# A change to a kernel

A Trainium2 kernel in raw Bass. Each change is traced through the code before it is run; then its result is given, and at the end why.

## The inputs

From the reference program:

~~~python
D_MODEL = 1024
BATCH = 1
SEQ = 512
DEPTH = 2
GRID_W = 64
CTX_LEN = 256
N_MIXERS = 4
HEAD_DIM = 64
ATTN_SCALE = HEAD_DIM ** -0.5
ROPE_THETA = 10000.0
NORM_EPS = 1e-6
Q_BLOCK = 128
N_MOD = 6
DA_HEADS = D_MODEL // (2 * HEAD_DIM)
NA_HEADS = D_MODEL // HEAD_DIM
NA_ROWS_MAX = 8
NA_COLS = 16
LRU_WIDTH = D_MODEL
LRU_BLOCK = 256
LRU_BLOCKS = LRU_WIDTH // LRU_BLOCK
LRU_CONV = 4
LRU_C = 8.0
GQA_Q_HEADS = D_MODEL // HEAD_DIM
GQA_KV_HEADS = GQA_Q_HEADS // 4
D_FF = 4 * D_MODEL
N_META = 16
BLOCK = 128
WINDOW = 128
RET_HEADS = 8
RET_QK_DIM = D_MODEL // 16
RET_V_DIM = D_MODEL // 8
ATT_Q_HEADS = 8
ATT_KV_HEADS = 2
ATT_GROUP = ATT_Q_HEADS // ATT_KV_HEADS
ATT_HEAD_DIM = D_MODEL // 16
ROPE_DIM = ATT_HEAD_DIM // 4
ROPE_THETA_2 = 500000.0
XPOS_THETA = 10000.0
D_FF_2 = 4 * D_MODEL
EPS = 1e-6
NEG_INF = -1e30
RET_QK = RET_HEADS * RET_QK_DIM
RET_V = RET_HEADS * RET_V_DIM
ATT_Q = ATT_Q_HEADS * ATT_HEAD_DIM
ATT_KV = ATT_KV_HEADS * ATT_HEAD_DIM
def setup_inputs(seed=0):
    out = dict(first_inputs(seed))
    for name, value in second_inputs(seed + 1).items():
        if name != "x":
            out[name + "_2"] = value
    return out
def setup_inputs(seed=0):
    import zlib
    import numpy as np
    out = dict(_drawn_inputs(seed))
    spreads = {}
    factors = {'norm1_g': 7.991,
     'a_q_norm_g': 8.0,
     'a_k_norm_g': 8.0,
     'a_lambda_q1': 4.96,
     'a_lambda_k1': 7.683,
     'a_lambda_q2': 4.882,
     'a_lambda_k2': 6.884,
     'a_subln_g': 3.7,
     'b_q_norm_g': 8.0,
     'b_k_norm_g': 8.0,
     'b_rpb': 23.563,
     'norm_mix_post_2': 7.536,
     'norm_ff_pre_2': 2.99,
     'norm_ff_post_2': 9.009,
     'attn_sink_2': 8.0}
    for name, (base, spread) in spreads.items():
        noise = np.random.default_rng([zlib.crc32(name.encode()), seed]).standard_normal(out[name].shape)
        drawn = base * np.exp(spread * noise) if base else spread * noise
        out[name] = jnp.asarray(drawn.astype(out[name].dtype))
    for name, factor in factors.items():
        out[name] = (out[name] * factor).astype(out[name].dtype)
    return out
~~~

## The kernel

This version passes the check below. Parts that the changes do not touch are left out, as marked.

~~~python
import itertools
from contextlib import ExitStack
import numpy as np
import concourse.bass as bass
from concourse import mybir
F32 = mybir.dt.float32
F32R = mybir.dt.float32r
ALU = mybir.AluOpType
ACT = mybir.ActivationFunctionType
AX = mybir.AxisListType.X
P = 128
D = 1024
KT = D // P
N_LAT, N_CTX, N_META = 512, 256, 16
N_ALL = N_LAT + N_CTX
N_HYB = N_META + N_LAT
HD = 64
# ... lines 18 to 45 left out
    def then_inc(self, sem, value):
        return self
    def wait_ge(self, sem, value):
        return self
# ... lines 50 to 53 left out
class Signals:
# ... lines 55 to 58 left out
    def tick(self, sem, *events, by=1):
        if sem not in self.sems:
            self.sems[sem] = self.new("s_" + sem)
        self.count[sem] = self.count.get(sem, 0) + by
        here = (self.sems[sem], self.count[sem])
        self.newest[sem.split("_")[0]] = here
        for event in events:
            self.place[event] = here
        return self.sems[sem], by
    def at(self, *event):
        return self.place.get(event, (None, 0))
# ... lines 70 to 75 left out
    def wait_ge(self, sem, value):
        if value > self.passed.get(id(sem), 0):
            self.passed[id(sem)] = value
            self.engine.wait_ge(sem, value)
# ... lines 80 to 150 left out
def paced(side, pieces, turns):
    done = 0
    for i in range(turns):
        if done * turns < (i + 1) * pieces:
            next(side, None)
            done += 1
        yield
    yield from side
# ... lines 159 to 177 left out
def program(nc, t):
    stack = ExitStack()
    with stack:
        base = nc.sbuf_base + (-nc.sbuf_base) % 64
        limit = nc.sbuf_top
        def sb(name, shape, dt, offset):
            size = int(np.prod(shape[1:])) * 4
            assert base + offset + size <= limit, (name, base + offset + size - limit)
            return nc.alloc_sbuf_tensor_at(name, shape, dt, offset=base + offset)
        CH = KT * P * 4
        N_RAW, N_SPLIT, LOOK = 3, 3, 2
# ... lines 189 to 196 left out
        o_lcl = o_scr + 6 * N_ALL * 4
        o_con = o_lcl + 4 * N_HYB * 4
        raw = [sb(f"weight_raw{i}", [P, KT, P], F32, i * CH) for i in range(N_RAW)]
# ... lines 200 to 202 left out
        SCR = sb("scratch", [P, 6, N_ALL], F32, o_scr)
# ... lines 204 to 217 left out
        MOD = [con(f"mod{i}", 96) for i in range(2)]
# ... lines 219 to 233 left out
        def vec(name, j=0, n=1):
            return VEC[:, VEC_COLS[name] + j:VEC_COLS[name] + j + n]
# ... lines 236 to 239 left out
        H_HI = sb("h_hi", [P, KT, N_ALL], F32R, o_h)
        H_LO = sb("h_lo", [P, KT, N_ALL], F32R, o_h + HB)
        OT = sb("attn_out_T", [P, KT, N_ALL], F32, o_r)
        QK = [sb(f"qk{i}", [P, 4, N_ALL], F32, o_r + HB + i * 4 * N_ALL * 4) for i in range(2)]
# ... lines 244 to 249 stand in the diff
        ROW = con("attn_rows", 3 * P)
        WT = con("weights_T", N_ALL)
        RBC = WT[:, 0:N_HYB]
        ON = [ROW[:, P * i:P * i + P] for i in range(2)]
        JUNK = ROW[:, 2 * P:3 * P]
        ATTN = SCR[:, 0:4, :].rearrange("p a b -> p (a b)")
        NS = [[ATTN[:, 512 * (2 * i + s):512 * (2 * i + s) + 512] for s in range(2)] for i in range(2)]
# ... lines 257 to 262 stand in the diff
        OR = sb("retention_out_T", [P, KT, N_HYB], F32, o_r)
        OA = sb("window_out_T", [P, 4, N_HYB], F32, o_r + KT * HYB)
        RQ = sb("ret_q", [P, 2, N_HYB], F32, o_z)
        RK = sb("ret_k", [P, 2, N_HYB], F32, o_z + 2 * HYB)
        RV = [sb(f"ret_v{i}", [P, 5, 256], F32, o_z + 4 * HYB + i * 5120) for i in range(2)]
        DEC = [sb(f"decay{i}", [P, REL_W], F32, o_z + 4 * HYB + 10240 + i * REL_W * 4) for i in range(3)]
        SD = sb("ret_scores", [P, 2, 5, 272], F32, o_scr)
        DEC.append(sb("decay3", [P, REL_W], F32, o_scr + 10 * 272 * 4))
        RSQ = sb("ret_squares", [P, 2, 272], F32, o_scr + 10 * 272 * 4 + REL_W * 4)
        AQ = sb("win_q", [P, 4, N_HYB], F32, o_z)
        AK = sb("win_k", [P, N_HYB], F32, o_z + 4 * HYB)
        AV = sb("win_v", [P, 5, P], F32, o_z + 6 * HYB)
        OR_HI = sb("ret_hi", [P, KT, N_HYB], F32R, o_z)
        OR_LO = sb("ret_lo", [P, KT, N_HYB], F32R, o_z + KT * HYB)
        OA_HI = sb("win_hi", [P, 4, N_HYB], F32R, o_scr)
        OA_LO = sb("win_lo", [P, 4, N_HYB], F32R, o_scr + 4 * HYB)
        TMP = sb("hybrid_tmp", [P, 4, N_HYB], F32, o_lcl)
        MO = sb("mix_out_T", [P, KT, N_HYB], F32, o_h + KT * HYB)
        HYB_HID = [sb(f"hybrid_hidden_{n}", [P, KT, N_HYB], F32R, o_z + i * KT * HYB)
# ... lines 282 to 286 left out
        W_S = SCR[:, :, :].rearrange("p a b -> p (a b)")
        WS = [[W_S[:, 416 * (2 * i + s):416 * (2 * i + s) + 416] for s in range(2)] for i in range(2)]
        WWT = [W_S[:, 1664 + 512 * s:1664 + 512 * s + 512] for s in range(2)]
# ... lines 290 to 294 left out
        signals = Signals(lambda name: stack.enter_context(nc.semaphore(name)))
        tick, at, note = signals.tick, signals.at, signals.note
# ... lines 297 to 299 left out
        TURN = 3
# ... lines 301 to 357 left out
        def x_all(k, n):
            return X[:, k, N_META:N_META + n]
        def x_hyb(k):
            return X[:, k, 0:N_HYB]
# ... lines 362 to 367 stand in the diff
        def heads_cost(layer):
            return 2 * product_cost(q_tokens(layer)) + 2 * product_cost(ALL) + sum(cost_N(6)) + 10.0
        def attention_groups(layer, n, units, heads, side, splits, output):
            tail, side = (), iter(side)
            for g in range(4):
                cost = (layer == 0) * 4 * 1.6
                if g < 3:
                    fill = Fill(3 * n + 1, heads_cost(layer) + cost,
                                beside(heads(g + 1), itertools.islice(side, 4), heads_cost(layer) / 6))
                else:
                    out = KT * product_cost(q_tokens(layer), 6)
                    fill = Fill(3 * n + 1, out + cost, splits(), itertools.islice(side, 1),
                                beside(output(), side, out / 5))
# ... lines 381 to 388 left out
        order, number, split_slot, done_with, bank_of = [], {}, {}, {}, {}
        def view_of(*job):
            return BANK[bank_of[job]]
        def tensor_program(e):
            holder, idle = [None] * 8, list(range(8))
            order.clear()
            def weight(key, split=True):
                n = len(order)
                order.append((key, split))
                number[key] = n
                if split:
                    split_slot[n] = sum(s for _, s in order) - 1
                return n
# ... lines 402 to 468 left out
            def product_N(job, weights, xhi, xlo, tiles, ready, last):
                pair, h, l = weights
                view = take(*job)
                for t_, lo in enumerate(tiles):
                    to = 2 * P * t_
# ... lines 474 to 539 left out
            def modulation(layer, m_from, m_to, by_pairs):
                def turn_rows(m0):
                    view = take("modc", layer, m0)
                    e.wait_ge(*at("rows", layer, m0))
                    for i in range(2):
                        m = e.matmul(view[:, 2 * i:2 * i + 2], ROWS[:, P * i:P * i + P], quarters,
                                     start=True, stop=True)
                    m.then_inc(*tick("pe_mod", ("modq", layer, m0)))
                    close("modc", layer, m0)
                for m0 in range(m_from, m_to, 2):
                    if m0 > m_from and by_pairs:
                        turn_rows(m0 - 2)
                    for i in range(2):
                        if m0 > m_from and i and not by_pairs:
                            turn_rows(m0 - 2)
                        n = weight((f"w_mod{layer}", m0 + i), split=False)
                        w = raw[n % N_RAW]
                        if i == 0:
                            view = take("mod", layer, m0)
                        e.wait_ge(*at("raw", n))
                        for k in range(KT):
                            m = e.matmul(view[32 * (k % 4):32 * (k % 4) + 32, P * i:P * i + P], csp[:, k, :],
                                         w[:, k, :], start=(k < 4), stop=(k >= 4))
                        m.then_inc(*tick("pe_mod", ("modp", layer, m0 + i)))
                        done_with[n] = ("modp", layer, m0 + i)
                        if i:
                            close("mod", layer, m0)
# ... lines 567 to 572 stand in the diff
                    view = take("mod0", k)
                    e.wait_ge(*at("first", k))
                    e.wait_ge(*at("cs"))
                    for i in range(2):
# ... lines 577 to 589 left out
                firsts = [(("qk", 0, 0, 0, kind), weight(("a_w_qkv", KT * kind))) for kind in range(2)]
# ... lines 591 to 679 left out
            def diff_units(g, fill, tail):
                b = g % 2
                def score(i):
# ... lines 683 to 689 left out
                    if qt < 4:
                        both = take("s", 0, g, i, 2)
                        scores(upper, 0, 0, N_LAT).then_inc(*tick("pe_scoreu", ("s", 0, g, i, 0)))
                        scores(both[:, 256:512], 1, N_LAT, N_ALL).then_inc(*tick("pe_scorel", ("half", 0, g, i)))
# ... lines 694 to 696 left out
                        scores(both, 0, N_LAT, N_ALL).then_inc(*tick("pe_scoreu", ("s", 0, g, i, 2)))
# ... lines 698 to 796 left out
            def mlp(name, xhi, xlo, hid, tok, ends, w1, w2, ready, side=()):
                side = iter(side)
# ... lines 799 to 816 left out
            def diffusion_layer(layer, side1, side2):
                attention_layer(layer, side1)
                return mlp(("mlp", layer), H_HI, H_LO, HID, q_tokens(layer), edge(layer), f"w_mlp1_{layer}",
                           f"w_mlp2_{layer}", normed(("n2", layer)), side2)
# ... lines 821 to 828 left out
            def hybrid_layer(layer):
# ... lines 830 to 1001 left out
                for m_ in range(KT - TURN):
                    run(product_T(("mixo", layer, m_), (f"w_mix_o{layer}", m_), OR_HI, OR_LO, tok, mixed))
                name = ("ffn", layer)
                turn(("mix", layer), ("ff", layer),
                     [last_product(("mixo", layer, m_), (f"w_mix_o{layer}", m_), OR_HI, OR_LO, tok, mixed)
                      for m_ in range(KT - TURN, KT)], [("ff", layer)],
                     [(("w1", name, 0, m), (f"w_ff1_{layer}", m), tok) for m in range(TURN)], U_HI, U_LO)
                return mlp(name, U_HI, U_LO, HYB_HID, tok, tok, f"w_ff1_{layer}", f"w_ff2_{layer}",
                           normed(("ff", layer)))
# ... lines 1011 to 1018 stand in the diff
            last = diffusion_layer(1, (), ())
            note("pe", "fence", "hybrid", "pe")
            turn(None, ("pre", 0), last, [("ret", 0)], first_retention(0), U_HI, U_LO)
            last = hybrid_layer(0)
            turn(("post", 0), ("pre", 1), last, [("ret", 1)], first_retention(1), U_HI, U_LO)
            last = hybrid_layer(1)
            turn(("post", 1), None, last, [], [], None, None)
            note("pe", "all", "pe")
        def scalar_program(e):
            split_to = [0]
            def split_ahead(job_weight):
                i, ahead, n = job_weight, LOOK, job_weight
                while ahead and i + 1 < len(order) and i + 1 < n + N_RAW + order[n][1]:
# ... lines 1032 to 1034 left out
            def split_up_to(i):
                while split_to[0] <= i and split_to[0] < len(order):
                    n = split_to[0]
                    split_to[0] += 1
                    if order[n][1]:
                        s = split_slot[n]
                        kt = source(order[n][0]).shape[1] // P
                        e.wait_ge(*at("raw", n))
                        if s >= N_SPLIT:
                            e.wait_ge(*at(*done_with[by_slot[s - N_SPLIT]]))
                        e.activation(whi[s % N_SPLIT][:, 0:kt, :], raw[n % N_RAW][:, 0:kt, :], ACT.Copy).then_inc(
# ... lines 1046 to 1060 left out
            def square(norm, k, span, x, *done):
# ... lines 1062 to 1065 left out
                if k == 0:
                    for s in over:
                        e.wait_ge(*at("stat", before, s))
                    to = SCR[:, 5, lo:hi]
                else:
# ... lines 1071 to 1074 left out
                    to = SCR[:, square_row(norm, k), lo:hi]
                e.activation(to, x[:, lo:hi], ACT.Square).then_inc(*tick("act_norm", ("sq", norm, k, span)))
            def high(norm, k, span, hhi):
                lo, hi = norm_tokens(norm).spans[span]
                if norm[0] in ("ff", "pre"):
                    e.wait_ge(*(at("xm", 1, 3, k, span) if norm == ("pre", 0) else at("px", norm_before[norm], k, span)))
                    e.activation(hhi[:, k, lo:hi], x_hyb(k)[:, lo:hi], ACT.Copy,
                                 scale=vec("ff_pre" if norm[0] == "ff" else "mix_pre", KT * norm[1] + k)).then_inc(
# ... lines 1083 to 1103 left out
            def first_norm():
                norm = ("n1", 0)
                for k in range(KT):
# ... lines 1107 to 1109 left out
                    to = SCR[:, 3 + k % 2, :] if k else SCR[:, 5, :]
                    e.activation(to, x_all(k, N_ALL), ACT.Square).then_inc(
# ... lines 1112 to 1114 left out
                e.activation(LOGD[:, :], vec("decay", 0, 32), ACT.Exp).then_inc(*tick("act_begin", ("decay",)))
                split_up_to(1)
                def high(k):
                    e.wait_ge(*at("nt", norm, k))
                    for s, (a, b) in enumerate(ALL.spans):
                        m = e.activation(H_HI[:, k, a:b], SCR[:, k % 2 * 4, a:b], ACT.Identity, bias=mod(0, 0, k, s))
                    m.then_inc(*tick("act_norm", ("hh", norm, k, 0), ("hh", norm, k, 1)))
                for k in range(KT):
# ... lines 1123 to 1125 left out
                    e.activation(FIRST_ROWS[k % 2], view_of("mod0", k)[:, 0:2 * P], ACT.Copy).then_inc(
                        *tick("act_mod", ("rows0", k)))
# ... lines 1128 to 1131 left out
                high(KT - 1)
            def modulation(layer, m_from, m_to, by_pairs):
                for m0 in range(m_from, m_to, 2):
                    for i in range(2):
# ... lines 1136 to 1145 stand in the diff
                b = g % 2
                before = False
                for hh in range(2):
                    for kind in range(2):
                        def evacuate(span, lo, hi):
# ... lines 1151 to 1155 left out
                            e.activation(QK[b][:, 2 * kind + hh, lo:hi], view[:, 0:hi - lo], ACT.Copy,
                                         scale=vec(gains[kind])).then_inc(
# ... lines 1158 to 1184 left out
            def diff_units(g, fill, tail):
# ... lines 1186 to 1190 left out
                def expo(i):
                    e.wait_ge(*at("max", 0, g, i))
                    e.wait_ge(*(at("w", 0, g, i - 1) if i else at("w", 0, g - 1, 11)))
                    if DIFF[i][1] < 4:
                        for j in range(2):
                            job = ("s", 0, g, i, j)
                            e.activation(SCR[:, j, 0:N_LAT], view_of(*job), ACT.Exp, bias=small(i, 4 + j),
                                         scale=factor(i, j), accum_out=small(i, 6 + j)).then_inc(
# ... lines 1199 to 1204 left out
                    else:
                        for j in range(2):
                            job = ("s", 0, g, i, j)
                            e.activation(SCR[:, j, N_LAT:N_ALL], view_of(*job)[:, 0:256], ACT.Exp, bias=small(i, 4 + j),
                                         scale=factor(i, j), accum_out=small(i, 6 + j)).then_inc(
# ... lines 1210 to 1218 left out
                def values(i):
                    e.wait_ge(*at("o", 0, g, i))
                    e.wait_ge(*(at("rms", 0, g, i - 1) if i else at("rms", 0, g - 1, 11)))
                    e.activation(JUNK, view_of("o", 0, g, i)[:, 0:P], ACT.Square, accum_out=small(i, 14)).then_inc(
# ... lines 1223 to 1234 left out
            def near_units(g, fill, tail):
                def expo(i):
                    for s in range(2):
                        x = NS[i % 2][s]
                        e.wait_ge(*at("max", 1, g, i, s))
                        e.activation(x, x, ACT.Exp, bias=small(i, s), accum_out=small(i, 2 + s)).then_inc(
# ... lines 1241 to 1286 left out
            def mlp(name, hid, tok, ends, w1, w2, finish, side=()):
                side = iter(side)
                a, n = tok.spans[0][0], tok.n
                for q in range(4):
                    for m in range(KT):
                        j = m % 2
                        first = q == 0 and m < TURN
                        split_ahead(number[w1, KT * q + m])
                        for span, (lo, hi) in enumerate((ends if first else tok).spans):
# ... lines 1296 to 1299 left out
                            e.activation(SCR[:, j, lo:hi], view_of(*job)[:, 0:hi - lo], ACT.Relu).then_inc(
# ... lines 1301 to 1303 left out
                        e.activation(hid[0][:, m, a:n], SCR[:, 2 + j, a:n], ACT.Copy).then_inc(
                            *tick("act_mlp", ("mh", name, q, m)))
                        if not first:
                            next(side, None)
                    for m in range(KT if q < 3 else KT - TURN):
                        split_ahead(number[w2, KT * q + m])
                        for span in range(len(tok.spans)):
                            finish(q, m, span)
                        next(side, None)
                run(side)
                split_ahead(number[w2, KT * 4 - TURN])
            def diffusion_layer(layer, side1, side2):
# ... lines 1316 to 1321 stand in the diff
                        for part in range(2):
                            last_tile(m, part)
                mlp(("mlp", layer), HID, q_tokens(layer), edge(layer), f"w_mlp1_{layer}", f"w_mlp2_{layer}", finish,
                    side2)
            def last_tile(m, span):
                square(("pre", 0), m, span, x_hyb(m), "xm", 1, 3, m)
                high(("pre", 0), m, span, U_HI)
            def hybrid_layer(layer):
# ... lines 1330 to 1433 left out
                def expo(i):
                    _, nq, ts, _ = geometry(units[i][1])
                    for s in range(2):
                        x = WS[i % 2][s][0:nq, 0:17 + P * len(ts)]
                        e.wait_ge(*at("max", 2, layer, i, s))
                        e.activation(x, x, ACT.Exp, bias=w_small(i, s, nq), accum_out=w_small(i, 2 + s, nq)).then_inc(
                            *tick("act_attn", ("w", 2, layer, i, s)))
                def turn_weights(i):
# ... lines 1442 to 1444 left out
                    for s in range(2):
                        view, to = view_of("t", 2, layer, i, s), WWT[s]
# ... lines 1447 to 1493 left out
                for m_ in range(KT - TURN):
                    split_ahead(number[w_mo, m_])
                    for span in range(2):
                        mixed(m_, span)
                split_ahead(number[w_mo, KT - TURN])
                turn(("mix", layer), ("ff", layer), TURN, lambda i, span: mixed(KT - TURN + i, span),
                     {i: (w1, i) for i in range(TURN)}, U_HI)
# ... lines 1501 to 1516 left out
                mlp(("ffn", layer), HYB_HID, tok, tok, f"w_ff1_{layer}", f"w_ff2_{layer}", finish, late_squares())
            for s, v in enumerate(("c", "c_ctx")):
                e.wait_ge(*at("vec"))
                e.wait_ge(*at("cs0"))
# ... lines 1521 to 1528 stand in the diff
                 {0: (w, 0), 1: (w, KT), 2: (w, 1)}, H_HI)
            fence("next")
            diffusion_layer(1, (), ())
            fence("hybrid")
            turn(None, ("pre", 0), TURN,
                 lambda i, span: last_tile(m0 + i, span),
                 {0: ("w_in0", 0), 1: ("w_in0", 4), 2: ("w_in0", 8)}, U_HI)
            hybrid_layer(0)
            turn(("post", 0), ("pre", 1), TURN,
                 lambda i, span: square(("post", 0), m0 + i, span, OR[:, m0 + i, :], "ffx", 0, 3, m0 + i),
                 {0: ("w_in1", 0), 1: ("w_in1", 4), 2: ("w_in1", 8)}, U_HI)
            hybrid_layer(1)
            turn(("post", 1), None, TURN,
                 lambda i, span: square(("post", 1), m0 + i, span, OR[:, m0 + i, :], "ffx", 1, 3, m0 + i), {}, None)
            note("act", "all", "act")
        def vector_program(e):
            split_to = [0]
            def split_ahead(n):
                i, ahead, last = n, LOOK, n + N_RAW + order[n][1]
                while ahead and i + 1 < len(order) and i + 1 < last:
# ... lines 1549 to 1614 left out
            def normalise(norm, span):
# ... lines 1616 to 1618 left out
                def low(k):
                    e.wait_ge(*at("hh", norm, k, span))
                    e.scalar_tensor_tensor(
                        out=H_LO[:, k, lo:hi], in0=SCR[:, k % 2, lo:hi],
                        scalar=mod(layer, 0 if name == "n1" else 3, k, s), in1=H_HI[:, k, lo:hi].bitcast(F32),
                        op0=ALU.add, op1=ALU.subtract).then_inc(*tick("dve_norm", ("hl", norm, k, span)))
# ... lines 1625 to 1643 left out
            def post_norm(norm, span, behind):
# ... lines 1645 to 1647 left out
                for k in range(KT):
# ... lines 1649 to 1655 left out
                    if k % 2 == 0:
                        e.wait_ge(*at("pt", norm, k, span))
                        e.tensor_tensor(x, x, tmp, ALU.add).then_inc(*tick("dve_norm", ("px", norm, k, span)))
# ... lines 1659 to 1663 left out
            def turn(post, norm, count, last, splits):
# ... lines 1665 to 1671 left out
                for i in range(count):
# ... lines 1673 to 1675 left out
                    if rows and i == ROWS_AT[count]:
                        next(tiles[0])
                        next(tiles[0])
                    if i in splits and i + 1 < count:
                        split_up_to(number[splits[i]])
                if rows:
                    for _ in range(3):
                        next(tiles[0])
                    mean_square(rows, 1)
                if count - 1 in splits:
                    split_up_to(number[splits[count - 1]])
                run(tiles[0])
                run(tiles[1])
            def modulation(layer, m_from, m_to, by_pairs):
                def add_bias(m0):
                    e.wait_ge(*at("modq", layer, m0))
                    e.tensor_tensor(MOD[layer][:, 2 * m0:2 * m0 + 4].rearrange("p (m s) -> p m s", s=2),
                                    view_of("modc", layer, m0)[:, 0:4].rearrange("p (m s) -> p m s", s=2),
                                    vec("b_mod", 48 * layer + m0, 2).unsqueeze(2).to_broadcast([P, 2, 2]),
                                    ALU.add).then_inc(
                        *tick("dve_mod", ("modd", layer, m0 + 1), ("free", "modc", layer, m0)))
                for m0 in range(m_from, m_to, 2):
                    for i in range(2):
                        if not i and not by_pairs:
                            yield 0.8
                    if m0 > m_from:
# ... lines 1702 to 1707 stand in the diff
                    e.wait_ge(*at("sq", norm, k))
                    e.wait_ge(*at("sum", norm, k - 1))
                    e.tensor_tensor(SCR[:, 5, :], SCR[:, 5, :], SCR[:, 3 + k % 2, :], ALU.add).then_inc(
                        *tick("dve_norm", ("sum", norm, k), ("sum", norm, k, 0), ("sum", norm, k, 1)))
# ... lines 1712 to 1720 left out
                e.tensor_scalar(SUBG[:, :], vec("subln"), 1.0 - LAM_INIT, None, ALU.mult).then_inc(
# ... lines 1722 to 1724 left out
                ms = MOD[0][:, 0:4 * KT].rearrange("p (v k s) -> p v k s", v=2, s=2)
                bias = vec("b_mod", 0, 2 * KT).rearrange("p (v k) -> p v k", v=2)
                def low(k):
                    e.wait_ge(*at("hh", norm, k, 1))
                    for s, (a, b) in enumerate(ALL.spans):
                        m = e.scalar_tensor_tensor(
                            out=H_LO[:, k, a:b], in0=SCR[:, k % 2 * 4, a:b], scalar=mod(0, 0, k, s),
                            in1=H_HI[:, k, a:b].bitcast(F32), op0=ALU.add, op1=ALU.subtract)
                    m.then_inc(*tick("dve_norm", ("hl", norm, k, 0), ("hl", norm, k, 1)))
                for k in range(KT):
                    e.wait_ge(*at("modq0", k))
                    e.tensor_tensor(ms[:, :, k, :], view_of("mod0", k)[:, 256:260].rearrange("p (v s) -> p v s", v=2),
                                    bias[:, :, k:k + 1].to_broadcast([P, 2, 2]), ALU.add).then_inc(
                        *tick("dve_mod", ("modd", 0, k), ("free", "mod0", k)))
                    e.wait_ge(*at("modd", 0, k))
                    e.tensor_scalar(GS[:, 2 * k:2 * k + 2], ms[:, 1, k, :], 1.0, vec("norm1", k), ALU.add,
                                    ALU.mult).then_inc(*tick("dve_mod", ("gs0", k)))
# ... lines 1742 to 1755 left out
            def gain_scale(norm):
# ... lines 1757 to 1760 left out
                e.wait_ge(*at("modd", layer, KT * (v + 1) - 1))
# ... lines 1762 to 1769 left out
            def add_residual(layer, v, k, job, span, a, b, events, *earlier):
                e.wait_ge(*at("modd", layer, KT * v + KT - 1))
                e.wait_ge(*at(*earlier))
                e.wait_ge(*at("prod", *job, span))
                e.scalar_tensor_tensor(out=x_all(k, b)[:, a:b], in0=view_of(*job, span)[:, 0:b - a],
                                       scalar=mod(layer, v, k, stream(a)), in1=x_all(k, b)[:, a:b], op0=ALU.mult,
                                       op1=ALU.add).then_inc(*tick("dve_norm", *events, ("free", *job, span)))
            def project_heads(layer, g, w):
# ... lines 1778 to 1781 left out
                def finish(hh, kind):
                    if layer == 0:
# ... lines 1784 to 1792 left out
                        e.tensor_tensor(xl, r1, r2, ALU.add).then_inc(*tick("dve_proj", ("xr", layer, g, hh, kind)))
# ... lines 1794 to 1834 left out
            def diff_units(g, fill, tail):
# ... lines 1836 to 1856 left out
                def expo(i):
# ... lines 1858 to 1861 left out
                    if qt < 4:
                        sums = small(i, 10, 2)
                        e.tensor_tensor(sums, small(i, 6, 2), small(i, 8, 2), ALU.add).then_inc(
# ... lines 1865 to 1875 left out
                    e.scalar_tensor_tensor(out=SCR[:, 2 + i % 2, k0:N_ALL], in0=SCR[:, 1, k0:N_ALL], scalar=small(i, 15),
                                           in1=SCR[:, 0, k0:N_ALL], op0=ALU.mult, op1=ALU.add).then_inc(
# ... lines 1878 to 1919 left out
            def attention_layer(layer, side):
# ... lines 1921 to 1928 left out
                def split_heads():
                    split_up_to(number[wo6, 0])
# ... lines 1931 to 1940 left out
                attention_groups(layer, count, units, lambda h: project_heads(layer, h, w), side, split_heads, output_part)
# ... lines 1942 to 1944 left out
                split_ahead(number[wo2, 0])
# ... lines 1946 to 1950 left out
                fence("mlp", layer)
            def mlp(name, hid, tok, w1, w2, finish, side=()):
                side = iter(side)
                a, n = tok.spans[0][0], tok.n
# ... lines 1955 to 1960 stand in the diff
                            e.wait_ge(*(at("mh", name, q, m - 2) if m > 1 else at("mh", name, q - 1, KT - 2 + m)))
                            e.wait_ge(*(at("ml", name, q, m - 2) if m > 1 else at("ml", name, q - 1, KT - 2 + m)))
                        e.tensor_tensor(SCR[:, 2 + j, a:n], SCR[:, j, a:n], SCR[:, j, a:n], ALU.mult).then_inc(
                            *tick("dve_mlp", ("msq", name, q, m)))
# ... lines 1965 to 1979 stand in the diff
            def low_parts(*more):
                while split_next:
                    low_part(("pre", 0), *split_next.pop(0))
                split_next.extend(more)
# ... lines 1984 to 1991 left out
            def diffusion_layer(layer, side1, side2):
                attention_layer(layer, side1)
                mlp(("mlp", layer), HID, q_tokens(layer), f"w_mlp1_{layer}", f"w_mlp2_{layer}", mlp_residual(layer),
                    side2)
            def rotate(x, job, sin, j, earlier, cos_part, event, tok):
# ... lines 1997 to 2006 left out
                e.tensor_tensor(x[:, first:], r1[:, first:], r2[:, first:], ALU.add).then_inc(*tick("dve_proj", event))
            def hybrid_layer(layer):
# ... lines 2009 to 2011 left out
                def centre_values(g, part, rows, nj):
# ... lines 2013 to 2021 left out
                    e.tensor_reduce(sums, v, AX, ALU.add).then_inc(*tick("dve_proj", ("rsum", layer, g, part)))
                    e.wait_ge(*at("rsum", layer, g, part))
                    e.scalar_tensor_tensor(
                        out=RV[g % 2][0:rows, 2 * part:2 * part + nj, :].rearrange("p j (s c) -> p (j s) c", s=2),
                        in0=sums.unsqueeze(2).to_broadcast([rows, 2 * nj, P]), scalar=-1.0 / P, in1=v, op0=ALU.mult,
                        op1=ALU.add).then_inc(*tick("dve_proj", ("rvd", layer, g, part), ("free", *job)))
# ... lines 2028 to 2094 left out
                def ret_variance(g, span):
                    rows = tok.rows(span)
                    view = view_of("rst", layer, g, span)[:, 0:6].rearrange("p (s t) -> p s t", s=2)
                    to = ret_var(g, span, 0)
# ... lines 2099 to 2173 left out
                def score(i):
# ... lines 2175 to 2179 left out
                    for s in range(2):
# ... lines 2181 to 2186 left out
                        e.scalar_tensor_tensor(out=x[:, 17:17 + nb], in0=view[0:nq, N_META:N_META + nb], scalar=root,
                                               in1=mask, op0=ALU.mult, op1=ALU.add).then_inc(
# ... lines 2189 to 2222 left out
                for m_ in range(KT):
# ... lines 2224 to 2246 left out
                    e.tensor_tensor(OR[:, m_, first:], TMP[:, j, first:], TMP[:, 2 + j, first:], ALU.add).then_inc(
                        *tick("dve_mix", ("mixed", layer, m_)))
                mixed_low(KT - 1)
                for m_ in range(KT - TURN + 1):
                    split_ahead(number[f"w_mix_o{layer}", m_])
                turn(("mix", layer), ("ff", layer), TURN, nothing, {i: (f"w_ff1_{layer}", i) for i in range(TURN)})
# ... lines 2253 to 2257 left out
            def add_part(layer, q, m, span):
# ... lines 2259 to 2262 left out
                e.tensor_tensor(OR[:, m, lo:hi], view_of(*job)[:, 0:hi - lo], OR[:, m, lo:hi], ALU.add).then_inc(
# ... lines 2264 to 2268 left out
            lam = SCR[:, 0, 0:256].rearrange("p (a c) -> p a c", a=4)
            both = SCR[:, 1, 0:128].rearrange("p (a c) -> p a c", a=2)
            e.wait_ge(*at("lambdas"))
            e.tensor_tensor(both, lam[:, 0::2, :], lam[:, 1::2, :], ALU.mult).then_inc(*tick("dve_begin", ("lam1",)))
# ... lines 2273 to 2280 stand in the diff
            fence("next")
            diffusion_layer(1, (), ())
            fence("hybrid")
            turn(None, ("pre", 0), TURN, lambda i, span: mlp_residual(1)(3, m0 + i, span, HALVES),
# ... lines 2285 to 2287 left out
            turn(("post", 0), ("pre", 1), TURN, lambda i, span: add_part(0, 3, m0 + i, span),
                 {0: ("w_in1", 0), 1: ("w_in1", 4), 2: ("w_in1", 8)})
            hybrid_layer(1)
            turn(("post", 1), None, TURN, lambda i, span: add_part(1, 3, m0 + i, span), {})
            note("dve", "all", "dve")
        def pool_program(e):
# ... lines 2294 to 2297 left out
            def add_square(norm, k, *spans):
                for span in spans:
                    lo, hi = norm_tokens(norm).spans[span]
                    if 0 < k < KT - 1:
                        e.wait_ge(*at("sq", norm, k, span))
                        e.wait_ge(*at("sum", norm, k - 1, span))
                        e.tensor_tensor(SCR[:, 5, lo:hi], SCR[:, 5, lo:hi], SCR[:, square_row(norm, k), lo:hi],
                                        ALU.add).then_inc(
# ... lines 2306 to 2315 left out
            def add_tile(norm, k, span):
# ... lines 2317 to 2319 left out
                e.tensor_tensor(x, x, SCR[:, k % 2, lo:hi], ALU.add).then_inc(
# ... lines 2321 to 2336 left out
            def modulation(m_from, m_to):
                for m0 in range(m_from, m_to, 2):
                    yield 1.6
# ... lines 2340 to 2374 left out
            def diff_units(g, fill, tail):
                def values(i):
                    e.wait_ge(*at("rms", 0, g, i))
                    e.tensor_scalar(small(i, 16), small(i, 14), 1.0 / P, small(i, 13), ALU.mult, ALU.add).then_inc(
# ... lines 2379 to 2385 left out
            def near_units(g, fill, tail):
                def bands(n):
                    for s in range(2):
# ... lines 2389 to 2394 left out
                        e.dma_start(BAND[(n + s) % 8][:, :, :].rearrange("p j r -> p (j r)"),
                                    t["rpb"][3 * h + kind]).then_inc(*tick(f"dma_rpb{s}", ("rpb", n + s), by=16))
                    for s in range(2):
                        x = BAND[(n + s) % 8][:, :, :]
                        e.wait_ge(*at("rpb", n + s))
                        e.tensor_tensor(x, x, outside[kind].unsqueeze(2).to_broadcast([P, 32, 8]), ALU.add).then_inc(
# ... lines 2401 to 2422 left out
            def attention_layer(layer, side):
# ... lines 2424 to 2427 left out
                def output_part():
                    for m in range(KT):
                        for lo, hi in tok.spans:
                            yield from cost_T(hi - lo, 6)
# ... lines 2432 to 2437 stand in the diff
                tok, units = kept(layer), WINDOW[layer]
                fence("ret", layer)
                for i in range(2):
                    m = e.memset(RV[i][:, 4, :], 0.0)
# ... lines 2442 to 2504 left out
                def score(i):
# ... lines 2506 to 2509 left out
                    for s in range(2):
                        if i > 1:
                            e.wait_ge(*at("w", 2, layer, i - 2, s))
                        e.tensor_copy(WS[i % 2][s][0:nq, 0:1], vec("sink", 8 * layer + pr + 4 * s)[0:nq]).then_inc(
# ... lines 2514 to 2527 left out
            e.dma_start(SHARED[:, :], t["con_shared"]).then_inc(*tick("dma_shared", ("shared",), by=16))
            e.dma_start(SCR[:, 0, 0:256], t["lambdas"]).then_inc(*tick("dma_lambdas", ("lambdas",), by=16))
            e.dma_start(X[:, :, 0:N_META], t["meta"]).then_inc(*tick("dma_meta", ("meta",), by=16))
# ... lines 2531 to 2542 left out
            e.dma_start(near, t["con_near"]).then_inc(*tick("dma_table", by=16))
            e.dma_start(TAB[:, :], t["con_hybrid"]).then_inc(*tick("dma_table", ("tables",), by=16))
# ... lines 2545 to 2550 left out
        def sync_program(e):
            e.dma_start(VEC[:, :], t["vec"]).then_inc(*tick("dma_vec", ("vec",), by=16))
            for j in range(KT // 2):
                k = slice(2 * j, 2 * j + 2)
                e.dma_start(X[:, k, N_META:N_META + N_LAT], t["x"][:, k, :]).then_inc(*tick(f"dma_x{j}", by=16))
                e.dma_start(X[:, k, N_META + N_LAT:], t["ctx"][:, k, :]).then_inc(*tick(f"dma_x{j}", ("x", j), by=16))
            def first_weights(*ks):
                for k in ks:
                    for i in range(2):
                        e.dma_start(FIRST[2 * k + i][:, :, :].rearrange("p k c -> p (k c)"),
                                    t["w_mod0"][KT * i + k]).then_inc(*tick(f"dma_first{k}", ("first", k), by=16))
            first_weights(0)
            for n, (key, split) in enumerate(order):
                if n == 2:
                    first_weights(*range(1, KT))
                if n == N_RAW:
                    e.dma_start(LCL[:, 0:1024], t["con_axial"]).then_inc(*tick("dma_axial", ("axial",), by=16))
                src = source(key)
                kt = src.shape[1] // P
                if n >= N_RAW and order[n - N_RAW][1]:
                    e.wait_ge(*at("hi", n - N_RAW))
                    e.wait_ge(*at("lo", n - N_RAW))
                elif n >= N_RAW:
                    e.wait_ge(*at(*done_with[n - N_RAW]))
                e.dma_start(raw[n % N_RAW][:, 0:kt, :].rearrange("p k c -> p (k c)"), src).then_inc(
# ... lines 2576 to 2603 left out
def tiles_of(w):
    k, n = w.shape
    kt = min(k // P, KT)
    w = w.reshape(k // (kt * P), kt, P, n // P, P).transpose(0, 3, 2, 1, 4)
    return np.ascontiguousarray(w.reshape(-1, P, kt * P))
# ... lines 2609 to 2616 left out
def host_vectors(a):
    both = lambda g: np.tile(g.reshape(HD, 1), (2, 1))
# ... lines 2619 to 2624 left out
    return np.ascontiguousarray(np.concatenate(parts, axis=1))
def shape_constants():
# ... lines 2627 to 2653 left out
    ang = ang[:, d // 2].T.astype(f)
# ... lines 2655 to 2666 left out
    return {"con_shared": shared, "con_near": near, "con_axial": np.ascontiguousarray(con_axial),
            "con_hybrid": np.ascontiguousarray(con_hybrid)}
def by_columns(x):
    return np.ascontiguousarray(x.reshape(8, GRID_W, -1).swapaxes(0, 1).reshape(x.shape))
def near_columns():
    q = np.stack([np.arange(16) + 16 * i for i in (0, 1, 3)])
    return q, np.stack([np.arange(32), np.r_[32:40, 8:32], 32 + np.arange(32)])
def layout(a):
    out = shape_constants()
# ... lines 2676 to 2681 stand in the diff
    c, r = np.clip(kc[:, None, :] - qc[:, :, None], -15, 15) + 15, np.arange(8)[None, :] - np.arange(8)[:, None] + 7
    out["rpb"] = np.ascontiguousarray(
        a["b_rpb"][0][:, r[None, None, :, None, :], c[:, :, None, :, None]].reshape(48, P, 256))
    for n in "ab":
        w = a[f"{n}_w_qkv"][0]
        out[f"{n}_w_qkv"] = np.concatenate([tiles_of(w[:, :2 * D]), wide_tiles(w[:, 2 * D:])])
    for n in "ab":
        wo = a[f"{n}_w_o"][0]
        out[f"{n}_w_o6"] = tiles_of(wo[:6 * P])
        out[f"{n}_w_o2"] = np.ascontiguousarray(
# ... lines 2692 to 2698 stand in the diff
        out[f"w_in{i}"] = with_wide(np.concatenate([w[:, :3 * D], w[:, q], w[:, 3 * D + 512:]], axis=1), D, 2 * D)
        out[f"w_ret_o{i}"] = tiles_of(a["w_ret_o_2"][i])
        out[f"w_att_o{i}"] = tiles_of(a["w_att_o_2"][i][side_by_side])
        out[f"w_mix_o{i}"] = tiles_of(a["w_mix_o_2"][i])
        out[f"w_ff1_{i}"] = tiles_of(a["w_ff1_2"][i])
        out[f"w_ff2_{i}"] = tiles_of(a["w_ff2_2"][i])
# ... lines 2705 to 2710 left out
def kernel(**inputs):
# ... lines 2712 to 2718 left out
    return np.ascontiguousarray(got.transpose(2, 1, 0).reshape(1, N_LAT, D))
~~~

## The check

Each version is built for the chip and then run in the instruction-level simulator with its race detector on. The run must end, and the outputs must be finite and agree with the reference within bounds. A version can fail by a data race, a semaphore race, a deadlock, NaN or inf, wrong values, a read of memory that it has not written, or a refusal by the build. The simulator fills memory that was never written with NaN and refuses most reads of bytes that still belong to an earlier tile.

## Change 1, to the kernel above

~~~diff
--- before.py
+++ after.py
@@ -244,6 +244,7 @@
         V = [sb(f"v{i}", [P, 6, 256], F32, o_r + HB + 8 * N_ALL * 4 + i * 6 * 256 * 4) for i in range(2)]
         HID = [sb(f"hidden_{n}", [P, KT, N_ALL], F32R, o_r + i * HB) for i, n in enumerate(("hi", "lo"))]
         LCL = sb("axial_table", [P, 1024], F32, o_lcl)
+        CROWS = sb("vector_rows", [P, 2, D], F32, o_lcl)
         AXC, AXS = LCL[:, 0:512], LCL[:, 512:1024]
         SCR2 = sb("rotate_scratch", [P, 1024], F32, o_lcl + 4096)
         BAND = [sb(f"band{i}", [P, 32, 8], F32, o_lcl + i * 256 * 4) for i in range(8)]
@@ -257,6 +258,7 @@
         NWT = [ATTN[:, 2048 + 512 * s:2560 + 512 * s] for s in range(2)]
         V_EDGE = [QK[i][:, 0:2, N_LAT:N_ALL] for i in range(2)]
         SQH = SCR[:, 4:6, :]
+        PRODUCT = SCR[:, 4:6, :].rearrange("p a b -> p (a b)")[:, 0:D]
         U_HI = sb("u_hi", [P, KT, N_HYB], F32R, o_h)
         U_LO = sb("u_lo", [P, KT, N_HYB], F32R, o_h + KT * HYB)
         TAB = sb("hybrid_tables", [P, 4 * N_HYB + REL_W + 3 * P], F32, o_h + 2 * KT * HYB)
@@ -362,6 +364,8 @@
         def mod(layer, v, k, s):
             j = 2 * (KT * v + k) + s
             return MOD[layer][:, j:j + 1]
+        def mod_row(layer, m, s):
+            return MOD[layer][:, 2 * m + s:2 * m + s + 1]
         def source(key):
             name, i = key
             return t[name][i]
@@ -567,6 +571,10 @@
                         if i or not by_pairs:
                             yield 1.6 if by_pairs else 0.8
                 turn_rows(m_to - 2)
+            def modulation_loads(layer):
+                for m in range(6 * KT):
+                    done_with[weight((f"w_mod{layer}", m), split=False)] = ("modp", layer, m)
+                    yield
             def first_norm():
                 norm = ("n1", 0)
                 def rows(k):
@@ -1011,8 +1019,7 @@
             def first_retention(layer):
                 return [(("rqk", layer, 0, kind), (f"w_in{layer}", 4 * kind), HYBRID) for kind in range(2)]
             first_norm()
-            last = diffusion_layer(0, modulation(0, 2 * KT, 6 * KT, True),
-                                   paced(modulation(1, 0, 6 * KT, False), 6 * KT, 56))
+            last = diffusion_layer(0, modulation(0, 2 * KT, 6 * KT, True), paced(modulation_loads(1), 6 * KT, 53))
             turn(None, ("n1", 1), last, [("next",)],
                  [(("qk", 1, 0, 0, 0), ("b_w_qkv", 0), LAT), (("qk", 1, 0, 0, 1), ("b_w_qkv", KT), ALL),
                   (("qk", 1, 0, 1, 0), ("b_w_qkv", 1), LAT)], H_HI, H_LO)
@@ -1136,10 +1143,14 @@
                         if not i and not by_pairs:
                             yield 0.8
                     e.wait_ge(*at("modp", layer, m0 + 1))
-                    e.wait_ge(*(at("modq", layer, m0 - 2) if m0 else at("modq", layer - 1, 46)))
+                    e.wait_ge(*at("modq", layer, m0 - 2))
                     e.activation(ROWS, view_of("mod", layer, m0)[:, 0:2 * P], ACT.Copy).then_inc(
                         *tick("act_mod", ("rows", layer, m0), ("free", "mod", layer, m0)))
                     yield 1.6 if by_pairs else 0.8
+            def vector_rows():
+                e.wait_ge(*at("crows"))
+                e.activation(CROWS[:, :, :], CROWS[:, :, :], ACT.Silu).then_inc(*tick("act_mod", ("crowss",)))
+                yield
             def project_heads(layer, g, w):
                 tok = {0: q_tokens(layer), 1: ALL}
                 gains = ("a_q", "a_k") if layer == 0 else ("b_q", "b_k")
@@ -1316,6 +1327,7 @@
                 attention_layer(layer, side1)
                 def finish(q, m, span):
                     if q == 3 and layer == 0:
+                        e.wait_ge(*at("modp", 1, 6 * KT - 1))
                         square(("n1", 1), m, span, x_all(m, N_ALL), "xm", layer, q, m)
                     if q == 3 and layer == 1:
                         e.wait_ge(*at("meta"))
@@ -1521,8 +1533,7 @@
                 m = e.activation(csp[:, :, s], vec(v, 0, 8), ACT.Silu)
             m.then_inc(*tick("act_begin", ("cs",)))
             first_norm()
-            diffusion_layer(0, modulation(0, 2 * KT, 6 * KT, True),
-                            paced(modulation(1, 0, 6 * KT, False), 6 * KT, 56))
+            diffusion_layer(0, modulation(0, 2 * KT, 6 * KT, True), vector_rows())
             m0, w = KT - TURN, "b_w_qkv"
             turn(None, ("n1", 1), TURN,
                  lambda i, span: square(("n1", 1), m0 + i, span, x_all(m0 + i, N_ALL), "xm", 0, 3, m0 + i),
@@ -1702,6 +1713,24 @@
                         add_bias(m0 - 2)
                     yield 1.6 if by_pairs else 0.8
                 add_bias(m_to - 2)
+            def modulation_rows(layer):
+                e.wait_ge(*at("crowss"))
+                for m in range(6 * KT):
+                    n = number[f"w_mod{layer}", m]
+                    w = raw[n % N_RAW][:, :, :].rearrange("p k c -> p (k c)")
+                    e.wait_ge(*at("raw", n))
+                    e.wait_ge(*at("modp", layer, m - 1))
+                    for s, to in enumerate((PRODUCT, w)):
+                        e.scalar_tensor_tensor(out=to, in0=w, scalar=1.0, in1=CROWS[:, s, :], op0=ALU.mult, op1=ALU.mult,
+                                               accum_out=mod_row(layer, m, s)).then_inc(
+                            *tick("dve_mod", ("modp", layer, m)))
+                    if m + 1 < 6 * KT:
+                        yield
+                e.wait_ge(*at("modp", layer, 6 * KT - 1))
+                both = MOD[layer][:, :].rearrange("p (m s) -> p m s", s=2)
+                e.tensor_tensor(both, both, vec("b_mod", 48 * layer, 48).unsqueeze(2).to_broadcast([P, 48, 2]),
+                                ALU.add).then_inc(*tick("dve_mod", *(("modd", layer, m) for m in range(6 * KT))))
+                yield
             def first_norm():
                 norm = ("n1", 0)
                 for k in range(1, KT - 1):
@@ -1955,6 +1984,8 @@
                 for q in range(4):
                     for m in range(KT):
                         split_ahead(number[w1, KT * q + m])
+                        if q or m >= TURN:
+                            next(side, None)
                         j = m % 2
                         e.wait_ge(*at("relu", name, q, m))
                         if m > 1 or q:
@@ -1965,15 +1996,13 @@
                         e.wait_ge(*at("mh", name, q, m))
                         e.tensor_tensor(hid[1][:, m, a:n], SCR[:, 2 + j, a:n], hid[0][:, m, a:n].bitcast(F32),
                                         ALU.subtract).then_inc(*tick("dve_mlp", ("ml", name, q, m)))
-                        if q or m >= TURN:
-                            next(side, None)
                         if (name[0], q, m) == ("ffn", 1, 0):
                             guard(name[1])
                     for m in range(KT if q < 3 else KT - TURN):
                         split_ahead(number[w2, KT * q + m])
+                        next(side, None)
                         for span in range(len(tok.spans)):
                             finish(q, m, span, tok)
-                        next(side, None)
                 run(side)
                 split_ahead(number[w2, KT * 4 - TURN])
             split_next = []
@@ -2273,8 +2302,7 @@
             e.wait_ge(*at("lam1"))
             e.tensor_reduce(SMALL[:, 0:2], both, AX, ALU.add).then_inc(*tick("dve_begin", ("lam2",)))
             first_norm()
-            diffusion_layer(0, modulation(0, 2 * KT, 6 * KT, True),
-                            paced(modulation(1, 0, 6 * KT, False), 6 * KT, 56))
+            diffusion_layer(0, modulation(0, 2 * KT, 6 * KT, True), paced(modulation_rows(1), 6 * KT, 53))
             m0, w = KT - TURN, "b_w_qkv"
             turn(None, ("n1", 1), TURN, lambda i, span: mlp_residual(0)(3, m0 + i, span, ALL),
                  {0: (w, 0), 1: (w, KT), 2: (w, 1)})
@@ -2432,6 +2460,9 @@
                 units, count = ((diff_units, len(DIFF)), (near_units, len(NEAR)))[layer]
                 attention_groups(layer, count, units, lambda h: project_heads(layer, h), side, split_heads, output_part)
                 fence("wo", layer)
+                if layer == 0:
+                    e.dma_start(CROWS[:, :, :].rearrange("p s k -> p (s k)"), t["c_rows"]).then_inc(
+                        *tick("dma_crows", ("crows",), by=16))
                 turn(("n2", layer), KT)
                 fence("mlp", layer)
             def hybrid_layer(layer):
@@ -2676,6 +2707,8 @@
     out["vec"] = host_vectors(a)
     lam = np.stack([a[n].reshape(-1) for n in ("a_lambda_q1", "a_lambda_k1", "a_lambda_q2", "a_lambda_k2")])
     out["lambdas"] = np.ascontiguousarray(np.broadcast_to(lam.reshape(1, -1), (P, 4 * HD)))
+    both = np.stack([a["c"].reshape(-1), a["c_ctx"].reshape(-1)])
+    out["c_rows"] = np.ascontiguousarray(np.broadcast_to(both.reshape(1, -1), (P, 2 * D)))
     rows = lambda x: np.ascontiguousarray(x.reshape(-1, KT, P).transpose(2, 1, 0))
     out["x"], out["ctx"], out["meta"] = rows(by_columns(a["x"][0])), rows(a["ctx"][0]), rows(a["meta_tokens_2"])
     qc, kc = near_columns()
@@ -2692,7 +2725,7 @@
             wo[6 * P:].reshape(2, P, 2, 4 * P).transpose(2, 1, 0, 3).reshape(2, P, KT * P))
     side_by_side = np.arange(512).reshape(2, 4, HD).transpose(1, 0, 2).reshape(-1)
     for i in range(2):
-        out[f"w_mod{i}"] = tiles_of(a["w_mod"][i])
+        out[f"w_mod{i}"] = np.ascontiguousarray(a["w_mod"][i].T.reshape(-1, P, D)) if i else tiles_of(a["w_mod"][i])
         out[f"w_mlp1_{i}"] = tiles_of(a["w_mlp1"][i])
         out[f"w_mlp2_{i}"] = tiles_of(a["w_mlp2"][i])
         w, q = a["w_in_2"][i], 3 * D + side_by_side
~~~

### Trace

1. The diff, hunk by hunk.
 - `CROWS` [P,2,1024] F32 at `o_lcl`, over `LCL` and `SCR2`.
 - `PRODUCT`: the first 1024 words of `SCR[:, 4:6, :]`.
 - `mod_row`: column 2m+s of `MOD[layer]`.
 - Tensor: `modulation_loads` only reserves 48 unsplit weights, with `done_with` set to `("modp", 1, m)`; paced over 53 turns.
 - Scalar: the `modulation` wait is simplified; `vector_rows` waits `crows`, applies Silu in place and signals `crowss`; it becomes side2 of layer 0; `square` for q 3 waits `modp 1 47`.
 - Vector: `modulation_rows` replaces the layer 1 side; in `mlp`, `next(side)` moves ahead of the relu wait and ahead of `finish`.
 - Pool: a DMA of `c_rows` into `CROWS` after fence `wo`.
 - Host: `c_rows` is added and `w_mod1` is laid out transposed.

2. Space and shape of `CROWS`. It takes 2·1024·4 = 8192 bytes per partition. The region after `o_lcl` is 4·528·4 = 8448 bytes, so it fits. `t["c_rows"]` is [128, 2048], matching the rearranged destination. `LCL` and `SCR2` serve layer 0's head rotation, which precedes `fence("wo", layer)`. The body of `fence` is left out; its place is after all attention groups.

3. Values. `a["w_mod"][1].T.reshape(-1, P, D)` makes tile m hold output channels 128m to 128m+127 on partitions and 1024 inputs along the free axis. The product with `CROWS[:, s, :]`, summed, is one modulation value per partition. `mod` reads column 2(8v+k)+s, which equals 2m+s for m = 8v+k. The bias adds columns 48 to 95 of `b_mod`, matching 48·layer. Shapes and layout agree.

4. Overwriting `w` and `PRODUCT`. For m = 0, the first instruction reads `w` and writes `PRODUCT`; the second reads `w` and writes `w`. Could the second destroy what the first still reads? Both are on the Vector engine, and the second walks the same addresses in the same order behind the first and itself reads the very view of `w` that it overwrites, so likely not, though no wait stands between them. For m = 1, `e.wait_ge(*at("modp", layer, m - 1))` orders the reuse of `PRODUCT`, since `modp` is placed last by the s = 1 instruction. The sync queue reuses `raw` after `done_with`, which is that same event.

5. Pacing on Vector. Side turns before q 3 w2 are 5 in q 0 w1 (m = 3 to 7), 8 in q 0 w2, 16 each in q 1 and q 2, and 8 in q 3 w1, total 53. In `paced`, trip i = 0 has 0 < 48, so the first turn pulls a piece. The 48th piece needs 47·53 = 2491 < 48(i+1), so i+1 = 52. All rows are issued before q 3 w2, where `square` on Scalar waits `("modp", 1, 47)`. That added wait therefore points to work Vector has already issued, and it also keeps row 5 of `SCR` from being written while `PRODUCT` is in use.

6. The first trip of the moved `next(side, None)`. Vector at q 0, m = 3 now runs `split_ahead(number[w1, 3])`, then `next(side, None)`. By step 5 this enters `modulation_rows`, whose first line is `e.wait_ge(*at("crowss"))`. Only after it come the `relu` wait and the `tensor_tensor` that squares `SCR[:, j]` into `SCR[:, 2 + j]` and signals `("msq", name, 0, 3)`. So `msq` of m = 3 is issued behind the wait for `crowss`.

7. Who signals `crowss`, and when? Only `vector_rows`, on Scalar, as side2 of `mlp`. In Scalar's `mlp`, q 0 with m = 0, 1, 2 has `first` true, so `if not first: next(side, None)` does nothing. The first pull is at m = 3, and it stands after
`e.activation(hid[0][:, m, a:n], SCR[:, 2 + j, a:n], ACT.Copy)`.
That copy reads `SCR[:, 3]` for m = 3 (j = 1), which Vector's square of m = 3 writes.

8. Could Scalar get past that copy without Vector's m = 3 square? Lines 1301 to 1303, between the relu and the copy, are left out, so the wait itself is not printed. The copy is the consumer of the square and must wait for `("msq", name, 0, 3)` to be right; otherwise the base kernel would copy the square of m = 1 and race with Vector. The base version passes, so that wait is there. Scalar instructions issue in program order, so Silu on `CROWS` stands behind the copy.

9. Can another path produce `crowss` earlier? `vector_rows()` is handed only to `diffusion_layer(0, ..., vector_rows())`, whose printed call passes `side2` to `mlp`; `attention_layer` gets `side1`. `split_ahead` has no link to the generator. The w2 loop and `run(side)` come later than m = 3. Pool's `crows` DMA is issued before `turn(("n2", layer), KT)` and is not the blocker. In the old placement Vector's `next(side)` followed `ml`, so `msq` of m = 3 would have been issued before the wait; the move removes exactly that ordering.

10. Is the wait on `crowss` perhaps skipped as already passed? `tick` gives `crowss` a new highest count on `act_mod`, after every `rows` event of layer 0. `wait_ge` skips only values of 0 and values not above one already waited for, and no earlier Vector wait can name this count. The wait is real.

11. The cycle. Vector waits for `crowss`; Scalar will issue the Silu after its m = 3 copy; that copy waits for `msq` of m = 3; Vector has it behind the `crowss` wait. No semaphore value or DMA arrival breaks it.

12. Weighing. Layout, space, bias columns and reuse of `raw` and `PRODUCT` hold. The cycle of steps 6 to 11 arises on every schedule, at the first paced turn of layer 0's mlp, before any output is written. The forecast is that Vector and Scalar wait on each other for ever.

Verdict before the run: it deadlocks (chance of passing: 4 in 100).

### Result

The version deadlocked.

~~~text
DeadlockException: Deadlock detected!
simulate(): machine quiescent with 19 timeline(s) still parked — deadlock:
  core 0 I-28557: parked on SemWait { wait: SyncWait { sync_type: semaphore, id: 121, ant_name: Some("s_dve_mlp"), wait_mode: sem_ge_imm, wait_value: Some(7), wait_reg: None }, receive_overhead_ns: 8 }
  core 0 I-33923: parked on SemWait { wait: SyncWait { sync_type: semaphore, id: 110, ant_name: Some("s_act_mod"), wait_mode: sem_ge_imm, wait_value: Some(25), wait_reg: None }, receive_overhead_ns: 11 }
  core 0 I-39793: parked on SemWait { wait: SyncWait { sync_type: semaphore, id: 108, ant_name: Some("s_act_norm"), wait_mode: sem_ge_imm, wait_value: Some(51), wait_reg: None }, receive_overhead_ns: 35 }
[cut]
~~~

## Trying a fix

Steps 6 to 11 found this cycle. `s_act_mod` 25 is `crowss`, after 8 `rows0` and 16 `rows` ticks; `s_dve_mlp` 7 is `msq` of m = 3, after six ticks for m = 0 to 2. Running `side2` before Scalar's `mlp` supplies `crowss` and keeps Vector's earlier pulls.

~~~diff
--- before.py
+++ after.py
@@ -1326,4 +1326,5 @@
             def diffusion_layer(layer, side1, side2):
                 attention_layer(layer, side1)
+                run(side2)
                 def finish(q, m, span):
                     if q == 3 and layer == 0:
~~~

Silu now needs only `crows`, whose DMA Pool issues before its `n2` turn, so Scalar signals `crowss` before any copy of `mlp`. The count stays 25, and layer 1 passes an empty side. The remaining risk is a second cycle through the three `raw` slots, since Vector now waits for modulation weights itself, or a race over `PRODUCT`. Both rest partly on left-out lines; the printed reuse waits make success likely. Chance of passing: 82 in 100.

The patched version passed the check.

The run confirms that issuing the Silu before Scalar's `mlp` breaks the cycle, and that the feared second cycle over `raw` or race over `PRODUCT` does not show; the patched version was not run on a chip. The patch cures the fault. It gives up a place for the Silu inside the loop: Scalar now waits for `crows` before its first relu of layer 0's `mlp`. No part of the change is lost.

## Why change 1 failed

The rule comes from the code: a wait must not precede, on its own engine, work that its signaller needs before it signals. In the original kernel Vector pulled `next(side, None)` after `ml`, when the square of that tile had already been issued, so no wait of the side work pulled there could hold that square back.

A chip would hang too: the Trainium skill's page on debugging hangs lists unsatisfiable semaphore waits as a cause. No chip run is shown.

The trace in hindsight. The forecast was right. Steps 6 to 8 decided it: the early pull on Vector, the late pull on Scalar, and the copy between them. Recounts hold: 8192 bytes against 8448 for `CROWS`, 5 + 8 + 16 + 16 + 8 = 53 turns, and 47·53 = 2491 placing the last piece at turn 52.

Step 8 rested on left-out lines for Scalar's wait on the square; the deadlock, and its end once the Silu alone was moved ahead of the loop, bear that wait out. Step 10's claim that the wait on `crowss` is real is borne out too. Step 2's reliance on the unprinted `fence` is not settled by this deadlock; the patched version passed with the same `CROWS` placement. The trace named no second fault, and none showed.

To carry over. When side work interleaved into per-engine loops is moved or given a new cross-engine wait, compare the exact trip and position at which each engine pulls it, and check that nothing the signaller needs before it signals is issued by the waiter after its wait.
